# A change to a kernel

A Trainium2 kernel in raw Bass. Each change is traced through the code before it is run; then its result is given, and at the end why.

## The inputs

From the reference program:

~~~python
D_MODEL = 1024
BATCH = 1
SEQ = 512
DEPTH = 1
POOL_WIDTH = D_MODEL // 2
POOL_WINDOWS = (2, 4, 8, 16)
N_POOL_GROUPS = len(POOL_WINDOWS)
POOL_GROUP = POOL_WIDTH // N_POOL_GROUPS
HEAD_DIM = 64
N_HEADS = (D_MODEL // 2) // HEAD_DIM
N_KV = 2
HEADS_PER_KV = N_HEADS // N_KV
Q_WIDTH = N_HEADS * HEAD_DIM
KV_WIDTH = N_KV * HEAD_DIM
CMP_STRIDE = 16
CMP_BLOCK = 2 * CMP_STRIDE
CMP_HIDDEN = 4 * HEAD_DIM
SLC_BLOCK = 64
N_SELECT = 16
WINDOW = 512
Q_BLOCK = SLC_BLOCK
ALIBI_MAX = 8.0
MIX_SIZES = (POOL_WIDTH, Q_WIDTH, KV_WIDTH, KV_WIDTH, KV_WIDTH, KV_WIDTH, KV_WIDTH, KV_WIDTH, 3 * N_HEADS, 2 * D_MODEL)
MIX_IN = sum(MIX_SIZES)
V_SLOTS = (3, 5, 7)
D_FF = 2816
ALPHA = (2.0 * DEPTH) ** 0.25
BETA = (8.0 * DEPTH) ** -0.25
LN_EPS = 1e-5
NEG = -1e30
FORCE = 1e9
kernel_name = 'hybrid_pool_nsa_macaron_block'
~~~

The reference program's inputs, by name, type and shape:

~~~text
x: float32 [1, 512, 1024]
c: float32 [1, 1024]
ln_in_g: float32 [1024]
ln_in_b: float32 [1024]
w_ada: float32 [1, 1024, 9216]
b_ada: float32 [1, 9216]
ffn1_w_in: float32 [1, 1024, 5632]
ffn1_w_out: float32 [1, 2816, 1024]
ln1_g: float32 [1, 1024]
ln1_b: float32 [1, 1024]
w_mix_in: float32 [1, 1024, 3864]
pool_w: float32 [1, 4, 128, 128]
pool_scale: float32 [1, 512]
cmp_pos_k: float32 [1, 32, 64]
cmp_k_w1: float32 [1, 2048, 256]
cmp_k_w2: float32 [1, 256, 64]
cmp_pos_v: float32 [1, 32, 64]
cmp_v_w1: float32 [1, 2048, 256]
cmp_v_w2: float32 [1, 256, 64]
w_branch_a: float32 [1, 512, 1024]
w_branch_b: float32 [1, 512, 1024]
w_mix_out: float32 [1, 1024, 1024]
ln2_g: float32 [1, 1024]
ln2_b: float32 [1, 1024]
ffn2_w_in: float32 [1, 1024, 5632]
ffn2_w_out: float32 [1, 2816, 1024]
ln3_g: float32 [1, 1024]
ln3_b: float32 [1, 1024]
~~~

## The kernel

This version passes the check below. Parts that the changes do not touch are left out, as marked.

~~~python
import math
from contextlib import ExitStack
import numpy as np
import concourse.bass as bass
from concourse import mybir
F32 = mybir.dt.float32
F32R = mybir.dt.float32r
ALU = mybir.AluOpType
ACT = mybir.ActivationFunctionType
AX = mybir.AxisListType
P = 128
D = 1024
T = 512
KT = D // P
TT = T // P
F = 2816
FT = F // P
HEADS, HEAD = 8, 64
GROUPS = 2
HPG = HEADS // GROUPS
STRIDE = 16
N_CMP = T // STRIDE - 1
# ... lines 23 to 44 left out
C_BADA, C_LNG, C_LNB, C_PSCALE, C_C = 0, 72, 104, 136, 140
# ... lines 46 to 52 left out
TURN_BANK = [4, 5, 7]
# ... lines 54 to 57 left out
HALF = T // 2
GROUP = 4
LATE = {1: [7], 2: [5, 6, 7]}
GROUP_BANK = {1: [0, 1, 2, 3], 2: [2, 3, 4, 5]}
SUM_BANK = 6
ROW_BANK = {1: [7, 5], 2: [7, 1]}
LOW_BANK = {1: 4, 2: 0}
SUMS_AT, ROWS_AT = (4, 1), (13, 5)
Z0 = {1: 0, 2: 7, 3: 12}
ZH0 = {1: 0, 2: 2}
S0 = {1: 0, 2: 7, 3: 14}
QA0 = {1: 0, 2: 6, 3: 10}
Q0 = {1: 4, 2: 11, 3: 16}
LOW_DVE = [[0, 5], [0]]
LOW_POOL = [[k for k in range(KT) if k not in LOW_DVE[h]] for h in range(2)]
FIRST_LOADS = [("a", 0), ("p", 0), ("a", 1), ("p", 1), ("a", 2), ("a", 3), ("p", 2), ("a", 4), ("a", 5), ("p", 3),
# ... lines 74 to 80 stand in the diff
O_X = SBUF_BASE
O_HHI = O_X + 4 * KT * T
O_HLO = O_HHI + 4 * KT * T
O_RAW = O_HLO + 4 * KT * T
O_WHI = O_RAW + 2 * 4096
O_WLO = O_WHI + 4 * 4096
O_ADARAW = O_WLO + 4 * 4096
O_ACC = O_ADARAW + 3 * 2048
O_SCR = O_ACC + 3 * 4096
O_REGION = O_SCR + 4 * 2048
# ... lines 91 to 97 left out
def part(h):
    return slice(HALF * h, HALF * h + HALF)
# ... lines 100 to 106 left out
def build(nc, xT, cols, ada_w, ada1, ffn_in, ffn_out, mix_w, pool_w, branch_w, mixout_w,
          w1, w2, pos, ident_in, dist_in, cbias_in, cmask_in, icnt_in, out):
    with ExitStack() as ctx:
# ... lines 110 to 112 left out
        X = at("X", [P, KT, T], O_X)
        h_hi = at("h_hi", [P, KT, T], O_HHI, F32R)
        h_lo = at("h_lo", [P, KT, T], O_HLO, F32R)
# ... lines 116 to 120 left out
        scr = at("scr", [P, 4, T], O_SCR)
        hh = at("hh", [P, KT, T], O_ADARAW)
        hbuf = at("hbuf", [P, KT, T], O_REGION + 20480)
# ... lines 124 to 135 left out
        V = at("V", [P, 2, TT, P], R + 12288)
# ... lines 137 to 143 left out
        cbias = at("cbias", [P, TT, HEADS, N_CMP], R + 40960)
# ... lines 145 to 147 left out
        Pc = at("Pc", [P, TT, HEADS, CPAD], R + 51200)
        cmask = at("cmask", [P, TT, CPAD], R + 55296)
        G = at("G", [P, TT, 24], R + 55808)
# ... lines 151 to 159 left out
        tokens = at("tokens", [P, TT, D], O_HHI)
# ... lines 161 to 164 left out
        ident = at("ident", [P, P], o)
        ones = at("ones", [P, P], o + 512)
# ... lines 167 to 169 left out
        mod = at("mod", [P, 6, 8], o + 2432)
# ... lines 171 to 175 left out
        st = at("st", [P, 8, TT], o + 4352)
        colp = at("colp", [P, 24], o + 4480)
        inv = at("inv", [P, 4], o + 4576)
        assert o + 4592 <= 229376
        psum = ctx.enter_context(nc.psum_tensor("psum", [P, 8, T], F32))
        def bank(n, w=T):
            return psum[:, n, 0:w]
        def sem(name):
            return ctx.enter_context(nc.semaphore(name))
# ... lines 185 to 198 left out
        ada_used = sem("ada_used")
        ada_acc_start = sem("ada_acc_start")
        ada_cols = sem("ada_cols")
        ada_taken = sem("ada_taken")
        dve_chain = sem("dve_chain")
        act_chain = sem("act_chain")
        s_added = sem("s_added")
# ... lines 206 to 211 stand in the diff
        rows_copied = sem("rows_copied")
        pick_made = sem("pick_made")
        cpad_made = sem("cpad_made")
        x_summed = sem("x_summed")
        x_sums_taken = sem("x_sums_taken")
        x_stats = sem("x_stats")
        first_rows = sem("first_rows")
# ... lines 219 to 226 stand in the diff
        tokens_dve = sem("tokens_dve")
        turned_back = sem("turned_back")
        last_act = sem("last_act")
        last_dve = sem("last_dve")
        cmp_turned = sem("cmp_turned")
        cmp_hidden_T = sem("cmp_hidden_T")
        var_done = sem("var_done")
        std_done = sem("std_done")
        mod_ready = sem("mod_ready")
        scaled = sem("scaled")
        xhat_done = sem("xhat_done")
        h_made = sem("h_made")
        h_hi_done = sem("h_hi_done")
        h_split = sem("h_split")
# ... lines 241 to 248 left out
        z_done = sem("z_done")
# ... lines 250 to 300 left out
        ADA_CHUNK = {1: 2, "mix": 5, 2: 8}
# ... lines 302 to 310 left out
        def _(sp):
            def panel(p, src, width=1024, slot=None):
                need(sp, split_done, p - 1)
                sp.dma_start(raw[:, slot, 0:width], src).then_inc(raw_landed[slot], 16)
            def ada_unit(phase, step, q):
                u = ADA_BASE[phase] + N_ADA[phase] * step + q
                need(sp, ada_used, u - (2 if N_ADA[phase] == 6 else 1))
                col = (ADA_CHUNK[phase] + q // 2) * 1024 + (q % 2) * 512
                sp.dma_start(ada_raw[:, q % 3, :], ada_w[step, :, col:col + 512]).then_inc(
# ... lines 320 to 371 left out
            for i in range(4):
                sp.dma_start(X[:, 2 * i:2 * i + 2, :], xT[:, 2 * i:2 * i + 2, :]).then_inc(
# ... lines 374 to 399 left out
            def branch_panel(i):
                m, j = divmod(i, 3)
                if m < KT:
                    src = branch_w[m, :, :] if j == 2 else mix_w[k8 + 2 * m + j, :, :]
# ... lines 404 to 416 left out
            for m in range(KT):
# ... lines 418 to 421 left out
                sp.dma_start(out[m, :, :], X[:, m, :]).then_inc(out_stored, 16)
            sp.wait_ge(out_stored, 16 * KT)
        @block.gpsimd
        def _(gp):
            gp.memset(ones[:, :], 1.0).then_inc(memset_done, 1)
            gp.memset(cpad[:, :, :], 0.0).then_inc(memset_done, 1)
            gp.memset(inv[:, 0:2], 0.5 / D)
            gp.memset(inv[:, 2:4], 1.0 / D).then_inc(memset_done, 1)
            def split(p, slot):
                gp.wait_ge(split_hi, p + 1)
                gp.tensor_tensor(w_lo[:, slot, :], raw[:, slot % 2, :], w_hi[:, slot, :].bitcast(F32),
                                 ALU.subtract).then_inc(split_done, 1)
# ... lines 434 to 454 left out
            def normalize(u):
                for t in range(TT - 1):
# ... lines 457 to 461 left out
            def low(L, h, m):
                gp.wait_ge(h_hi_done, 8 + 16 * (L - 1) + 8 * h + m + 1)
                gp.tensor_tensor(h_lo[:, m, part(h)], hh[:, m, part(h)], h_hi[:, m, part(h)].bitcast(F32),
                                 ALU.subtract).then_inc(h_low_pool, 1)
# ... lines 466 to 493 left out
        def _(pe):
# ... lines 495 to 499 left out
            def panel_over_h(p, wslot, b, h_wait=None):
                pe.wait_ge(split_done, p + 1)
                for k in range(KT):
                    if h_wait is not None:
                        pe.wait_ge(h_split, h_wait + k + 1)
                    ins = product(bank(b), wslot, k, h_hi[:, k, :], h_lo[:, k, :], k == 0, k == KT - 1)
                ins.then_inc(panels_used, 1)
            def turn_modulation(s, b, taken):
                need(pe, ada_taken, taken)
                for m in range(8):
                    ins = pe.transpose(psum[:, b + m // 4, (m % 4) * P:(m % 4) * P + P],
                                       acc[:, s, m * P:(m + 1) * P], ident[:, :])
                ins.then_inc(ada_cols, 1)
            def first_modulation_rows(k):
# ... lines 514 to 517 left out
                if k >= 2:
                    pe.wait_ge(first_mod, k - 1)
# ... lines 520 to 524 left out
            def first_modulation_cols(k):
                b = 6 + k % 2
                pe.wait_ge(first_rows_taken, k + 1)
                for i in range(2):
                    ins = pe.matmul(psum[:, b, 2 * P + 2 * i:2 * P + 2 * i + 2], arow[:, k, P * i:P * i + P],
                                    ones[:, 0:2], start=True, stop=True)
                ins.then_inc(first_cols, 1)
            def first_norm():
                for m in range(KT):
# ... lines 534 to 536 left out
                    pe.matmul(psum[q:q + 32, 0, :], ones[:, 0:32], X[:, m, :], start=(m < 2), stop=(m >= 6))
                    pe.wait_ge(x_squared if m % 2 else sq_done, m // 2 + 1)
                    ins = pe.matmul(psum[64 + q:96 + q, 0, :], ones[:, 0:32], hbuf[:, m, :],
                                    start=(m < 2), stop=(m >= 6))
                ins.then_inc(x_summed, 1)
            def first_norm_columns():
                pe.wait_ge(pick_made, 5)
                pe.wait_ge(x_sums_taken, 1)
                for t in range(TT):
                    ins = pe.matmul(psum[:, 1, 2 * t:2 * t + 2], sqsum[:, t * P:(t + 1) * P], pick[:, :],
                                    start=True, stop=True)
                ins.then_inc(x_stats, 1)
            def first_norm_row(i):
                pe.wait_ge(stats_small, i + 1)
                for t in range(TT):
                    ins = pe.matmul(psum[:, 2 + i, t * P:(t + 1) * P], st[:, (0, 5)[i], t:t + 1].broadcast_to([P, P]),
# ... lines 553 to 561 stand in the diff
                    for m in tiles:
                        ins = pe.transpose(psum[:, 2 * t + m // 4, (m % 4) * P:(m % 4) * P + P],
# ... lines 564 to 577 stand in the diff
                            pe.wait_ge(var_done, 6)
                        turn(t, range(4 * half, 4 * half + 4)).then_inc(tokens_turned, 1)
                for m in range(KT):
                    half = m // 4
                    if m % 4 == 0:
                        pe.wait_ge(tokens_act, 2 * half + 2)
                        pe.wait_ge(tokens_dve, 2 * half + 2)
                    for t in range(TT):
                        ins = pe.transpose(psum[:, 2 * (m % 4) + half, t * P:(t + 1) * P],
                                           tokens[:, t, m * P:(m + 1) * P], ident[:, :])
                    ins.then_inc(turned_back, 1)
            def turned_sums(L, h):
                late = len(LATE[L])
                for i, added in enumerate((sum_half, q_half)):
                    pe.wait_ge(added, ZH0[L] + late * (h + 1))
                    for t in range(2):
                        to = HALF * i + P * t
                        ins = pe.transpose(psum[:, SUM_BANK, to:to + P], scr[:, i, HALF * h + P * t:HALF * h + P * t + P],
                                           ident[:, :])
                ins.then_inc(stats_ready, 1)
            def rows(L, h):
                pe.wait_ge(stats_small, 2 * L + h + 1)
                for i in range(2):
                    for t in range(2):
                        to = HALF * i + P * t
                        ins = pe.transpose(psum[:, ROW_BANK[L][h], to:to + P],
                                           st[:, (7, 6)[i], 2 * h + t:2 * h + t + 1].broadcast_to([P, P]), ident[:, :])
# ... lines 605 to 610 left out
            def group(L):
                p0 = (B_MIX, B_FFN2)[L - 1]
                for h in range(2):
                    for k in range(KT):
# ... lines 615 to 621 left out
                        for m in range(GROUP):
                            ins = product(psum[:, GROUP_BANK[L][m], part(h)], k // 2, GROUP * (k % 2) + m,
                                          h_hi[:, k, part(h)], h_lo[:, k, part(h)], k == 0, k == KT - 1)
# ... lines 625 to 628 left out
            def feed_forward(n):
# ... lines 630 to 635 left out
                if n == 1:
                    for i in range(FIRST * KT):
                        k, m = divmod(i, FIRST)
                        if m == 0:
                            pe.wait_ge(h_split, k + 1)
# ... lines 641 to 648 left out
                        ins = product(bank(m), (i // 8) % 4, i % 8, h_hi[:, k, :], h_lo[:, k, :], k == 0, k == KT - 1)
# ... lines 650 to 654 left out
                else:
                    group(2)
                    pe.wait_ge(xhat_done, 40)
                    for k in range(KT):
                        if k % 4 == 0:
                            pe.wait_ge(split_done, base + GROUP + k // 4 + 1)
                        for gu in range(2):
                            ins = product(bank(gu), k // 4, 2 * (k % 4) + gu, h_hi[:, k, :], h_lo[:, k, :],
# ... lines 663 to 673 left out
                zb = Z0[1 if n == 1 else 3]
                ada0 = 0 if n == 1 else 6
                def out_tiles(it):
                    for m4 in range(3 if it == 1 and n == 1 else 4):
# ... lines 678 to 680 left out
                        if not isinstance(it, int) or m >= 2:
                            pe.wait_ge(z_done, zb + m - 1)
# ... lines 683 to 696 left out
                if n == 1:
                    for h in range(2):
                        pe.wait_ge(z_done, 6 + h)
                        k = 0
                        for j, kn in enumerate(OUT_SPLIT):
                            if h == 0:
                                pe.wait_ge(split_done, ob + 21 + j + 1)
                            for kk in range(kn):
                                ins = product(psum[:, 5 - h, part(h)], 1 + j, kk, act_hi[:, k, part(h)],
                                              act_lo[:, k, part(h)], k == 0, k == FT - 1)
# ... lines 707 to 716 left out
            for i in range(WARM):
                pe.matmul(psum[:, 7, 0:P], ones[:, :], ones[:, :], start=True, stop=True)
            first_norm()
            first_norm_columns()
            first_modulation_rows(0)
            pe.wait_ge(ident_landed, 16)
            first_norm_row(0)
# ... lines 724 to 729 stand in the diff
                n = MIX8.index(name)
                if name in ("q1", "q2"):
                    pe.wait_ge(kv_blocks, 4 if name == "q1" else 8)
                elif n > KT:
                    pe.wait_ge(act_evac, n - 3)
                elif name == "u3":
                    pe.wait_ge(xhat_done, 24)
# ... lines 737 to 754 left out
            for t in range(TT):
                ins = pe.transpose(psum[:, 4, P * t:P * t + P], vT[:, 0, t * P:(t + 1) * P], ident[:, :])
# ... lines 757 to 760 left out
            for kt in range(HID_T):
                ins = pe.transpose(psum[:, 3, P * kt:P * kt + P], scr[:, 0, P * kt:P * kt + P], ident[:, :])
# ... lines 763 to 779 left out
            for t in range(TT):
                for j in range(HPG):
                    col = ((t % 2) * HPG + j) * 2 * N_CMP
                    ins = pe.matmul(psum[:, 6 + t // 2, col:col + 2 * N_CMP], qT[:, j, t * P:(t + 1) * P],
# ... lines 784 to 812 left out
            for t in range(TT):
# ... lines 814 to 826 left out
            for g in range(GROUPS):
                pe.wait_ge(poolout_split, g + 1)
                for t in range(TT):
# ... lines 830 to 839 left out
            def turn(u, i):
# ... lines 841 to 853 left out
                col = 0
# ... lines 855 to 925 left out
            for m in range(LATE[2][0]):
# ... lines 927 to 929 left out
                if m >= 2:
                    pe.wait_ge(z_done, Z0[2] + m - 1)
# ... lines 932 to 939 left out
            for h in range(2):
                for i, m in enumerate(LATE[2]):
                    p = B_MIXOUT + m
                    if h == 0 and i < 2:
                        pe.wait_ge(z_done, Z0[2] + m - 1)
# ... lines 945 to 948 left out
                    for k in range(KT):
                        ins = product(psum[:, (m + h) % 2, part(h)], p % 4, k, mixed_hi[:, k, part(h)],
                                      mixed_lo[:, k, part(h)], k == 0, k == KT - 1)
# ... lines 952 to 957 left out
        def _(act):
            chain = [0]
            def link(ins):
                chain[0] += 1
                ins.then_inc(act_chain, 1)
                act.wait_ge(act_chain, chain[0])
# ... lines 964 to 976 left out
            def square(L, m):
                act.wait_ge(z_done, Z0[L] + m + 1)
                if m >= 2:
                    act.wait_ge(q_added, QA0[L] + max(m - 2, 1))
                act.activation(scr[:, 2 + m % 2, :], X[:, m, :], ACT.Square).then_inc(sq_done, 1)
# ... lines 982 to 985 left out
            def norm():
# ... lines 987 to 990 left out
                def make_h(m):
                    act.wait_ge(xhat_done, m + 1)
                    act.wait_ge(first_mod, m + 1)
                    act.activation(hbuf[:, m, :], X[:, m, :], ACT.Identity,
                                   bias=mod[:, 1, m:m + 1], scale=mod[:, 0, m:m + 1]).then_inc(h_made, 1)
                def make_hi(m):
                    act.wait_ge(h_made, m)
# ... lines 998 to 1007 stand in the diff
                for m in range(KT):
                    for p in FIRST_SPLITS[m]:
                        split(p, p % 4, loads_of(p))
                        todo[0] += 1
                    if m + 1 < KT:
                        make_h(m + 1)
                        make_hi(m + 1)
# ... lines 1015 to 1019 left out
            def scale_x(L, m):
                act.wait_ge(xhat_done, (8, 24, 40)[L] if L else m + 1)
                act.activation(X[:, m, :], X[:, m, :], ACT.Identity,
                               bias=mod[:, 3, m:m + 1], scale=mod[:, 2, m:m + 1]).then_inc(x_scaled, 1)
            def square_half(L, i, h):
# ... lines 1025 to 1027 left out
                if m < KT - 1:
                    act.wait_ge(q_added, QA0[L] + m - 2)
                to = psum[:, ROW_BANK[L][h], 0:HALF] if m == KT - 1 else scr[:, 2 + m % 2, part(h)]
                act.activation(to, X[:, m, part(h)], ACT.Square).then_inc(sq_half, 1)
            def norm_halves(L):
# ... lines 1033 to 1038 left out
                def make_first(h):
                    act.wait_ge(xhat_done, 8 + 16 * (L - 1) + 8 * h + 1)
                    act.activation(h_hi[:, 0, part(h)], X[:, 0, part(h)], ACT.Identity,
                                   bias=mod[:, 1, 0:1], scale=mod[:, 0, 0:1]).then_inc(h_hi_done, 1)
                def make(h, m):
                    act.wait_ge(xhat_done, 8 + 16 * (L - 1) + 8 * h + m + 1)
                    to = psum[:, LOW_BANK[L], 0:HALF] if m in LOW_DVE[h] else hh[:, m, part(h)]
                    act.activation(to, X[:, m, part(h)], ACT.Identity,
                                   bias=mod[:, 1, m:m + 1], scale=mod[:, 0, m:m + 1]).then_inc(h_made, 1)
                    act.wait_ge(h_made, 7 + 14 * (L - 1) + 7 * h + m)
                    act.activation(h_hi[:, m, part(h)], to, ACT.Copy).then_inc(h_hi_done, 1)
# ... lines 1050 to 1077 left out
                    make(1, m)
                split_before(p0 + 2)
                if L == 1:
                    act.dma_start(cmask[:, :, :], cmask_in[:, :, :]).then_inc(mixc_landed, 16)
                    act.dma_start(dist[:, :], dist_in[:, :]).then_inc(mixc_landed, 16)
                for m in range(4):
                    scale_x(L, m)
                split_before(p0 + 3)
# ... lines 1086 to 1096 stand in the diff
                for half in range(2):
                    for t in TOKEN_ACT:
                        act.wait_ge(tokens_turned, 4 * half + t + 1)
                        act.activation(tokens[:, t, 512 * half:512 * half + 512], bank(2 * t + half), ACT.Identity,
                                       bias=st[:, 7, t:t + 1], scale=st[:, 5, t:t + 1]).then_inc(tokens_act, 1)
                act.wait_ge(mod_ready, 4)
                for m in LAST_ACT:
                    act.wait_ge(turned_back, m + 1)
                    act.activation(X[:, m, :], bank(2 * (m % 4) + m // 4), ACT.Identity,
                                   bias=mod[:, 3, m:m + 1], scale=mod[:, 2, m:m + 1]).then_inc(last_act, 1)
            def feed_forward(n):
                base, cb = in_base(n), chunk_base(n)
                def chunk(it, c2, b=None):
                    c = 2 * it + c2
                    if not (isinstance(c, int) and c == 0):
                        act.wait_ge(hidden_made, cb + c)
                        act.activation(act_hi[:, c - 1, :] if isinstance(c, int) else
                                       act_hi[:, bass.ds(c - 1, 1), :].rearrange("p o t -> p (o t)"),
                                       scr[:, 1 - c2, :], ACT.Copy).then_inc(act_hi_done, 1)
# ... lines 1116 to 1119 left out
                    act.activation(scr[:, c2, :], bank(2 * c2 if b is None else b), ACT.Tanh,
                                   scale=0.5).then_inc(tanh_done, 1)
# ... lines 1122 to 1149 left out
                act.activation(act_hi[:, FT - 1, :], scr[:, (FT - 1) % 2, :], ACT.Copy).then_inc(act_hi_done, 1)
            act.dma_start(colv[:, :], cols[:, :]).then_inc(cols_landed, 16)
            act.dma_start(ident[:, :], ident_in[:, :]).then_inc(ident_landed, 16)
            act.wait_ge(cols_landed, 16)
            act.activation(cact[:, :], colv[:, C_C:C_C + 8], ACT.Tanh, scale=0.5).then_inc(c_tanh, 1)
            act.preload_act_table(ACT.Sqrt)
            for m in range(0, KT, 2):
                act.wait_ge(x_landed[m // 2], 16)
                act.activation(hbuf[:, m, :], X[:, m, :], ACT.Square).then_inc(sq_done, 1)
# ... lines 1159 to 1173 left out
            def take_q(j):
                wait_used(taken(f"q{j}"))
                act.activation(qT[:, j, :], bank(MIX_BANK[f"q{j}"]), ACT.Copy, scale=HEAD ** -0.5).then_inc(act_evac, 1)
# ... lines 1177 to 1185 left out
            act.activation(vT[:, 0, :], bank(MIX_BANK["gate"]), ACT.Tanh, scale=0.5).then_inc(act_evac, 1)
# ... lines 1187 to 1194 left out
            sq = scr[:, 1, 0:256]
            act.activation(sq, hb, ACT.Square).then_inc(cmp_sq, 1)
            act.wait_ge(cmp_arg, 1)
            act.activation(sq, sq, ACT.Tanh, scale=GELU_A).then_inc(cmp_tanh, 1)
# ... lines 1199 to 1217 left out
            def take_turned(u, i):
# ... lines 1219 to 1224 left out
                src = bank(TURN_BANK[i % 3], w * len(heads)).rearrange("p (h c) -> p h c", c=w)
                act.activation(dst, src, ACT.Copy).then_inc(turned_act, 1)
# ... lines 1227 to 1236 left out
            for g in range(4):
                act.wait_ge(pool_mixed, g + 1) if g < 3 else act.wait_ge(panels_used, taken("poolw"))
                act.activation(pool_hi[:, g, :], bank(4 + g), ACT.Copy,
                               scale=colv[:, C_PSCALE + g:C_PSCALE + g + 1]).then_inc(poolout_hi, 1)
# ... lines 1241 to 1263 left out
            for m in range(KT):
                b = 4 * (m % 2)
                for q in range(2):
# ... lines 1267 to 1269 left out
                    act.activation(tab[:, m % 2, q, :], bank(b + q), ACT.Tanh, scale=0.5).then_inc(br_tanh, 1)
# ... lines 1271 to 1288 left out
        def _(dve):
            chain = [0]
            def link(ins):
                chain[0] += 1
                ins.then_inc(dve_chain, 1)
                dve.wait_ge(dve_chain, chain[0])
            summed = [0]
            def sums(L, m):
# ... lines 1297 to 1301 left out
                dve.wait_ge(z_done, Z0[L] + m + 1)
                a = X[:, 0, :] if m == 1 else scr[:, 0, :]
                dve.tensor_tensor(scr[:, 0, :], a, X[:, m, :], ALU.add).then_inc(s_added, 1)
            def squares(L, m):
                dve.wait_ge(sq_done, Q0[L] + m + 1)
                if m > 1:
                    dve.wait_ge(q_added, QA0[L] + m - 1)
                a = scr[:, 2, :] if m == 1 else scr[:, 1, :]
                dve.tensor_tensor(scr[:, 1, :], a, scr[:, 2 + m % 2, :], ALU.add).then_inc(q_added, 1)
            def modulation(b, chunk):
                for i in range(2):
                    ins = dve.tensor_reduce(colp[:, 4 * i:4 * i + 4],
                                            bank(b + i).rearrange("p (m c) -> p m c", c=P), AX.X, ALU.add)
                link(ins)
                dve.tensor_tensor(ada[:, 8 * chunk:8 * chunk + 8], colp[:, 0:8],
                                  colv[:, C_BADA + 8 * chunk:C_BADA + 8 * chunk + 8],
                                  ALU.add).then_inc(ada_taken, 1)
            def norm_columns(L):
                g = colv[:, C_LNG + 8 * L:C_LNG + 8 * L + 8]
                b = colv[:, C_LNB + 8 * L:C_LNB + 8 * L + 8]
                if L < 3:
                    sh = ada[:, 24 * L:24 * L + 8]
                    sc = ada[:, 24 * L + 8:24 * L + 16]
                    link(dve.tensor_scalar(mod[:, 5, :], sc, 1.0, None, ALU.add))
                    dve.scalar_tensor_tensor(mod[:, 0, :], mod[:, 5, :], -0.5, g, ALU.mult, ALU.mult)
                    link(dve.tensor_tensor(mod[:, 1, :], mod[:, 5, :], b, ALU.mult))
                    dve.tensor_scalar(mod[:, 2, :], g, -0.5 * ALPHA, None, ALU.mult)
                    dve.tensor_scalar(mod[:, 3, :], b, ALPHA, None, ALU.mult)
                    dve.tensor_tensor(mod[:, 1, :], mod[:, 1, :], sh, ALU.add).then_inc(mod_ready, 1)
                else:
                    dve.tensor_scalar(mod[:, 2, :], g, -0.5, None, ALU.mult)
                    dve.tensor_scalar(mod[:, 3, :], b, 1.0, None, ALU.mult).then_inc(mod_ready, 1)
            def first_norm():
                stats = psum[:, 1, :]
                dve.wait_ge(x_stats, 1)
                dve.tensor_copy(st[:, 0, :], stats[:, 0:2 * TT:2]).then_inc(stats_small, 1)
                dve.wait_ge(stats_small, 1)
                link(dve.tensor_tensor(st[:, 2, :], stats[:, 0:2 * TT:2], st[:, 0, :], ALU.mult))
                link(dve.tensor_tensor(stats[:, 16:20], stats[:, 1:2 * TT:2], st[:, 2, :], ALU.subtract))
                dve.tensor_scalar(stats[:, 20:24], stats[:, 16:20], 0.0, EPS, ALU.max, ALU.add).then_inc(var_done, 1)
                dve.wait_ge(std_done, 1)
                link(dve.reciprocal(st[:, 6, :], stats[:, 24:28]))
                link(dve.tensor_tensor(stats[:, 28:32], stats[:, 20:24], st[:, 6, :], ALU.mult))
                link(dve.tensor_tensor(stats[:, 32:36], stats[:, 28:32], st[:, 6, :], ALU.mult))
# ... lines 1346 to 1362 stand in the diff
                link(dve.tensor_tensor(st[:, 6, :], st[:, 5, :], st[:, 5, :], ALU.mult))
                link(dve.tensor_tensor(st[:, 6, :], st[:, 6, :], st[:, 3, :], ALU.mult))
                dve.scalar_tensor_tensor(st[:, 5, :], st[:, 6, :], 3.0, st[:, 5, :], ALU.subtract,
                                         ALU.mult).then_inc(stats_small, 1)
            def late_bank(L, i, h):
                return 5 - h if L == 1 else (LATE[L][i] + h) % 2
            def late_part(L, i):
                m = LATE[L][i]
# ... lines 1371 to 1373 left out
                dve.tensor_tensor(scr[:, 0, :], scr[:, 0, :], X[:, m, :], ALU.add).then_inc(s_added, 1)
            def late_tile(L, i, h):
# ... lines 1376 to 1383 left out
                dve.scalar_tensor_tensor(X[:, m, part(h)], psum[:, late_bank(L, i, h), part(h)], mod[:, 4, m:m + 1],
                                         X[:, m, part(h)], ALU.mult, ALU.add).then_inc(z_half, 1)
            def late_sum(L, i, h):
# ... lines 1387 to 1389 left out
                dve.scalar_tensor_tensor(scr[:, 0, part(h)], psum[:, late_bank(L, i, h), part(h)], mod[:, 4, m:m + 1],
                                         scr[:, 0, part(h)], ALU.mult, ALU.add).then_inc(sum_half, 1)
            def late_square(L, i, h):
# ... lines 1393 to 1397 left out
                else:
                    dve.wait_ge(q_added, QA0[L] + LATE[L][0] - 1)
                src = psum[:, ROW_BANK[L][h], 0:HALF] if m == KT - 1 else scr[:, 2 + m % 2, part(h)]
                dve.tensor_tensor(scr[:, 1, part(h)], src, scr[:, 1, part(h)], ALU.add).then_inc(q_half, 1)
            def variance(L, h):
                ts = slice(2 * h, 2 * h + 2)
                stats = psum[:, ROW_BANK[L][h], 0:16]
                dve.wait_ge(stats_ready, 2 * (L - 1) + h + 1)
                dve.wait_ge(q_half, ZH0[L] + len(LATE[L]) * (h + 1))
                link(dve.tensor_reduce(stats[:, 0:4].rearrange("p (i t) -> p i t", i=2),
                                       bank(SUM_BANK).rearrange("p (i t c) -> p i t c", i=2, c=P), AX.X, ALU.add))
                link(dve.tensor_scalar(st[:, 7, ts], stats[:, 0:2], 1.0 / D, None, ALU.mult))
                link(dve.scalar_tensor_tensor(st[:, 2, ts], stats[:, 0:2], 1.0 / D, st[:, 7, ts], ALU.mult, ALU.mult))
                link(dve.scalar_tensor_tensor(stats[:, 6:8], stats[:, 2:4], 1.0 / D, st[:, 2, ts],
                                              ALU.mult, ALU.subtract))
                dve.tensor_scalar(stats[:, 8:10], stats[:, 6:8], 0.0, EPS, ALU.max, ALU.add).then_inc(var_done, 1)
            def factor(L, h):
# ... lines 1415 to 1417 left out
                link(dve.reciprocal(st[:, 5, ts], stats[:, 10:12]))
                link(dve.tensor_tensor(stats[:, 12:14], stats[:, 8:10], st[:, 5, ts], ALU.mult))
                link(dve.tensor_tensor(stats[:, 14:16], stats[:, 12:14], st[:, 5, ts], ALU.mult))
                dve.scalar_tensor_tensor(st[:, 6, ts], stats[:, 14:16], 3.0, st[:, 5, ts], ALU.subtract,
                                         ALU.mult).then_inc(stats_small, 1)
            def normalize(L, h, m):
# ... lines 1424 to 1426 left out
                dve.tensor_tensor(X[:, m, part(h)], X[:, m, part(h)], psum[:, b, 0:HALF], ALU.subtract).then_inc(scaled, 1)
                dve.wait_ge(scaled, n)
                dve.tensor_tensor(X[:, m, part(h)], X[:, m, part(h)], psum[:, b, HALF:], ALU.mult).then_inc(xhat_done, 1)
            def first_h(L, h):
                dve.wait_ge(mod_ready, L + 1)
                dve.wait_ge(xhat_done, 8 + 16 * (L - 1) + 8 * h + 1)
                link(dve.tensor_scalar(psum[:, LOW_BANK[L] if h else SUM_BANK, 0:HALF], X[:, 0, part(h)],
                                       mod[:, 0, 0:1], mod[:, 1, 0:1], ALU.mult, ALU.add))
            def low(L, h, k):
                dve.wait_ge(h_hi_done, 8 + 16 * (L - 1) + 8 * h + k + 1)
                src = psum[:, SUM_BANK if k == 0 and h == 0 else LOW_BANK[L], 0:HALF]
                dve.tensor_tensor(h_lo[:, k, part(h)], src, h_hi[:, k, part(h)].bitcast(F32),
                                  ALU.subtract).then_inc(h_low_dve, 1)
# ... lines 1440 to 1486 left out
            def last_tokens():
                dve.wait_ge(stats_small, 2 * 3 + 2)
# ... lines 1489 to 1497 left out
                for m in range(KT):
                    if m not in LAST_ACT:
                        dve.wait_ge(turned_back, m + 1)
                        dve.tensor_scalar(X[:, m, :], bank(2 * (m % 4) + m // 4), mod[:, 2, m:m + 1],
                                          mod[:, 3, m:m + 1], ALU.mult, ALU.add).then_inc(last_dve, 1)
            def ada_unit(phase, step, q):
# ... lines 1504 to 1512 left out
                else:
                    dve.wait_ge(ada_used, u - N_ADA[phase] + 1)
                    dve.scalar_tensor_tensor(a, ada_raw[:, q % 3, :], sc, a, ALU.mult, ALU.add).then_inc(ada_used, 1)
            def feed_forward(n):
                base, cb = in_base(n), chunk_base(n)
                def lo(c, b):
# ... lines 1519 to 1524 left out
                    dve.tensor_tensor(lo_, scr[:, b, :], hi.bitcast(F32), ALU.subtract).then_inc(act_split, 1)
                def chunk(it, c2, with_ada, b=None):
# ... lines 1527 to 1531 left out
                    dve.scalar_tensor_tensor(scr[:, c2, :], scr[:, c2, :], 1.0, bank(b0),
                                             ALU.add, ALU.mult).then_inc(gated, 1)
# ... lines 1534 to 1541 left out
                    dve.tensor_tensor(scr[:, c2, :], scr[:, c2, :], bank(b0 + 1), ALU.mult).then_inc(hidden_made, 1)
# ... lines 1543 to 1556 left out
            def residual(L, gate_chunk, factor, used):
# ... lines 1558 to 1560 left out
                tiles = LATE[L][0] if L < 3 else KT
                for m in range(tiles):
# ... lines 1563 to 1567 left out
                    if m == 0:
                        dve.wait_ge(ada_taken, cols0 + 1)
                        link(dve.tensor_scalar(mod[:, 4, :], ada[:, 8 * gate_chunk:8 * gate_chunk + 8], factor,
# ... lines 1571 to 1577 left out
                    dve.scalar_tensor_tensor(X[:, m, :], bank(y_bank + m % 2), mod[:, 4, m:m + 1], X[:, m, :],
                                             ALU.mult, ALU.add).then_inc(z_done, 1)
# ... lines 1580 to 1582 left out
                if L < 3:
                    squares(L, tiles - 1)
            dve.memset(pick[:, :], 0.0).then_inc(pick_made, 1)
            dve.wait_ge(pick_made, 1)
            for q in range(4):
                dve.memset(pick[32 * q:32 * q + 1, q // 2:q // 2 + 1], 1.0 / D).then_inc(pick_made, 1)
            dve.wait_ge(c_tanh, 1)
            link(dve.scalar_tensor_tensor(cact[:, :], cact[:, :], 1.0, colv[:, C_C:C_C + 8], ALU.add, ALU.mult))
# ... lines 1591 to 1594 left out
            link(dve.tensor_scalar(first_b[:, :], colv[:, C_BADA + 8:C_BADA + 16], 1.0, None, ALU.add))
            link(dve.tensor_scalar(mod[:, 4, :], g0, -0.5, None, ALU.mult))
            dve.tensor_scalar(mod[:, 2, :], g0, -0.5 * ALPHA, None, ALU.mult)
            dve.tensor_scalar(mod[:, 3, :], b0, ALPHA, None, ALU.mult).then_inc(mod_ready, 1)
            for m in range(1, KT, 2):
                dve.wait_ge(x_landed[m // 2], 16)
                dve.tensor_tensor(hbuf[:, m, :], X[:, m, :], X[:, m, :], ALU.mult).then_inc(x_squared, 1)
            dve.wait_ge(x_summed, 1)
            dve.tensor_copy(sqsum[:, :], bank(0)).then_inc(x_sums_taken, 1)
            def first_columns(k):
                dve.wait_ge(first_cols, k + 1)
                shift_, scale_ = psum[:, 6 + k % 2, 2 * P:2 * P + 1], psum[:, 6 + k % 2, 2 * P + 2:2 * P + 3]
                link(dve.scalar_tensor_tensor(mod[:, 5, k:k + 1], scale_, first_b[:, k:k + 1], b0[:, k:k + 1],
                                              ALU.add, ALU.mult))
                dve.scalar_tensor_tensor(mod[:, 0, k:k + 1], scale_, first_b[:, k:k + 1], mod[:, 4, k:k + 1],
                                         ALU.add, ALU.mult)
                dve.scalar_tensor_tensor(mod[:, 1, k:k + 1], shift_, colv[:, C_BADA + k:C_BADA + k + 1],
# ... lines 1612 to 1618 stand in the diff
                    dve.wait_ge(rows_ready, 1)
                else:
                    dve.wait_ge(rows_copied, 2)
                dve.tensor_tensor(X[:, m, :], X[:, m, :], scr[:, 2, :] if m else bank(2),
                                  ALU.subtract).then_inc(scaled, 1)
# ... lines 1624 to 1644 stand in the diff
            ob1 = B_FFN1 + IN_PANELS
            residual(1, 2, 0.25, lambda m: ob1 + 3 * m + 3)
            norm_halves(1)
            def taken(name):
                return B_MIX + MIX.index(name) + 1
            dve.wait_ge(h_low_pool, low_ready(1, 1, 7)[1])
            for i in range(4):
# ... lines 1652 to 1656 left out
            for kv, name in enumerate(("kc", "vc")):
                dve.wait_ge(panels_used, B_MIX + GROUP)
                for half in range(2):
                    for r in range(2):
                        for g in range(GROUPS):
                            src = psum[64 * g:64 * g + 64, kv, r:T:2].rearrange("p (n i) -> p i n", i=8)
# ... lines 1663 to 1666 left out
                            ins = dve.tensor_tensor(dst, src, pp, ALU.add)
                            if r == 1:
                                ins.then_inc(kv_blocks, 1)
            for g, w in enumerate(WINDOWS):
# ... lines 1671 to 1675 left out
                link(dve.tensor_tensor(s[:, 1:528], u[:, 1:528], u[:, 0:527], ALU.add))
                step = 2
                cur, oth = s, scr[:, 2:4, :].rearrange("p a t -> p (a t)")
                while step < w:
                    lo_ = 2 * step - 1
                    link(dve.tensor_tensor(oth[:, lo_:528], cur[:, lo_:528], cur[:, lo_ - step:528 - step], ALU.add))
# ... lines 1682 to 1685 left out
                link(dve.scalar_tensor_tensor(s[:, 16:528], cur[:, 16:528], 1.0 / w, u[:, 16:528],
                                              ALU.mult, ALU.subtract))
                dve.tensor_tensor(s[:, 16:32], head, u[:, 16:32], ALU.subtract).then_inc(pool_delta, 1)
                if g >= 1:
                    dve.wait_ge(pool_hi_done, g)
                    dve.tensor_tensor(pool_lo[:, g - 1, :], pads[:, 2 + (g - 1) % 2, 16:528],
                                      pool_hi[:, g - 1, :].bitcast(F32), ALU.subtract).then_inc(pool_split, 1)
            dve.wait_ge(pool_hi_done, 4)
            dve.tensor_tensor(pool_lo[:, 3, :], pads[:, 3, 16:528],
                              pool_hi[:, 3, :].bitcast(F32), ALU.subtract).then_inc(pool_split, 1)
            hb = psum[:, 2, 0:256]
            sq = scr[:, 1, 0:256]
            dve.wait_ge(cmp_sq, 1)
            link(dve.tensor_scalar(sq, sq, GELU_B, 1.0, ALU.mult, ALU.add))
# ... lines 1700 to 1702 left out
            dve.scalar_tensor_tensor(scr[:, 0, 0:256], sq, 1.0, hb, ALU.add, ALU.mult).then_inc(cmp_act, 1)
# ... lines 1704 to 1716 left out
            dve.tensor_scalar(G[:, :, :], gt, 0.5, 0.5, ALU.mult, ALU.add).then_inc(gates_taken, 1)
            Pv = Pc[:, :, :, 0:N_CMP]
            dve.wait_ge(mixc_landed, 16 * 5)
            for t in range(TT):
                dve.wait_ge(cmp_scored, t // 2 + 1)
                col = (t % 2) * HEADS * N_CMP
                src = psum[:, 6 + t // 2, col:col + HEADS * N_CMP].rearrange("p (j g n) -> p g j n", g=2, n=N_CMP)
                last = dve.tensor_tensor(Pc[:, t, :, 0:N_CMP].rearrange("p (g j) n -> p g j n", g=2), src,
                                         cbias[:, t, :, :].rearrange("p (g j) n -> p g j n", g=2), ALU.add)
            link(last)
            link(dve.tensor_reduce(cst[:, 0, :], Pv, AX.X, ALU.max))
            def over_blocks(v):
                return v.rearrange("p (h o) -> p h o", o=1).broadcast_to([P, TT * HEADS, N_CMP])
            Pm = Pc[:, :, :, :].rearrange("p t h n -> p (t h) n")[:, :, 0:N_CMP]
            dve.tensor_tensor(Pm, Pm, over_blocks(cst[:, 0, :]), ALU.subtract).then_inc(cmp_shifted, 1)
            def shift(u, t):
# ... lines 1733 to 1739 left out
                for hd in range(2):
                    n = 8 * u + 2 * t + hd
                    dve.tensor_tensor_reduce(Pr[:, u % 2, hd, P_OFF[t]:P_OFF[t] + w], bank(b + hd, w),
                                             abias[j % 2][:, hd, T - w:T], -1.0, 1e30, ALU.add, ALU.min,
                                             nmax[:, n:n + 1]).then_inc(shifted, 1)
            def scales(u, part):
# ... lines 1746 to 1760 left out
            def take_turned(u, i):
# ... lines 1762 to 1767 left out
                src = bank(TURN_BANK[i % 3], w * len(heads)).rearrange("p (h c) -> p h c", c=w)
                dve.tensor_copy(dst, src).then_inc(turned_dve, 1)
            def take_heads(j):
                dve.wait_ge(o_hi_done, j + 1)
                dve.tensor_tensor(o_lo[:, j, :], bank(O_BANK), o_hi[:, j, :].bitcast(F32),
                                  ALU.subtract).then_inc(o_split, 1)
# ... lines 1774 to 1786 left out
            for g in range(4):
                dve.wait_ge(poolout_hi, g + 1)
                dve.scalar_tensor_tensor(pool_lo[:, g, :], bank(4 + g), colv[:, C_PSCALE + g:C_PSCALE + g + 1],
                                         pool_hi[:, g, :].bitcast(F32), ALU.mult, ALU.subtract).then_inc(poolout_split, 1)
# ... lines 1791 to 1812 left out
            def mixed_lo_part(m):
                dve.wait_ge(br_hi, m + 1)
                dve.tensor_tensor(mixed_lo[:, m, :], tab[:, m % 2, 0, :], mixed_hi[:, m, :].bitcast(F32),
                                  ALU.subtract).then_inc(br_split, 1)
            for m in range(KT):
# ... lines 1818 to 1821 left out
                for q in range(2):
                    dve.wait_ge(br_tanh, 2 * m + q + 1)
                    dve.scalar_tensor_tensor(tab[:, m % 2, q, :], tab[:, m % 2, q, :], 1.0, bank(b + 2 + q),
                                             ALU.add, ALU.mult).then_inc(br_gated, 1)
                dve.wait_ge(br_gated, 2 * m + 2)
                dve.tensor_tensor(tab[:, m % 2, 0, :], tab[:, m % 2, 0, :], tab[:, m % 2, 1, :],
                                  ALU.add).then_inc(br_mixed, 1)
# ... lines 1829 to 1902 left out
    ins = {}
    for name in arrays:
        arrays[name] = np.ascontiguousarray(arrays[name])
        ins[name] = nc.dram_tensor(f"in_{name}", arrays[name].shape, F32, kind="ExternalInput").ap()
# ... lines 1907 to 1912 left out
~~~

## The check

Each version is built for the chip and then run in the instruction-level simulator with its race detector on. The run must end, and the outputs must be finite and agree with the reference within bounds. A version can fail by a data race, a semaphore race, a deadlock, NaN or inf, wrong values, a read of memory that it has not written, or a refusal by the build. The simulator fills memory that was never written with NaN and refuses most reads of bytes that still belong to an earlier tile.

## Change 1, to the kernel above

~~~diff
--- before.py
+++ after.py
@@ -74,7 +74,7 @@
                ("a", 6), ("a", 7), ("p", 4), ("p", 5), ("p", 6)]
 FIRST_SPLITS = [[1], [2], [3], [4], [], [5], [6], []]
 AHEAD = 2
-WARM = 10
+WARM, WARM_AGAIN = 10, 5
 TOKEN_ACT = [1, 3]
 LAST_ACT = [0, 2, 4, 6]
 SBUF_BASE = 16512
@@ -206,6 +206,8 @@
         q_added = sem("q_added")
         sq_done = sem("sq_done")
         x_squared = sem("x_squared")
+        h0_made = sem("h0_made")
+        h0_hi = sem("h0_hi")
         stats_ready = sem("stats_ready")
         stats_small = sem("stats_small")
         rows_ready = sem("rows_ready")
@@ -219,8 +221,9 @@
         first_rows_taken = sem("first_rows_taken")
         first_cols = sem("first_cols")
         first_mod = sem("first_mod")
-        last_turned = sem("last_turned")
-        mean_squared = sem("mean_squared")
+        last_columns = sem("last_columns")
+        sq_last = sem("sq_last")
+        q_last = sem("q_last")
         tokens_turned = sem("tokens_turned")
         shift_made = sem("shift_made")
         tokens_act = sem("tokens_act")
@@ -553,9 +556,9 @@
                                     ident[:, :], start=True, stop=True)
                 ins.then_inc(rows_ready, 1)
             def last_norm():
-                def columns(col, src):
-                    for t in range(TT):
-                        ins = pe.matmul(psum[:, 6, col + 2 * t:col + 2 * t + 2], src[:, t * P:(t + 1) * P], inv[:, 2:4],
+                def columns(b, col, src, tiles=range(TT)):
+                    for t in tiles:
+                        ins = pe.matmul(psum[:, b, col + 2 * t:col + 2 * t + 2], src[:, t * P:(t + 1) * P], inv[:, 2:4],
                                         start=True, stop=True)
                     return ins
                 def turn(t, tiles):
@@ -564,14 +567,12 @@
                                            X[:, m, t * P:(t + 1) * P], ident[:, :])
                     return ins
                 pe.wait_ge(s_added, S0[3] + 6)
-                columns(0, scr[:, 0, :])
+                columns(6, 0, scr[:, 0, :]).then_inc(stats_ready, 1)
                 pe.wait_ge(z_done, Z0[3] + 8)
-                for b in (5, 7):
-                    for t in range(TT):
-                        ins = pe.transpose(psum[:, b, t * P:(t + 1) * P], X[:, KT - 1, t * P:(t + 1) * P], ident[:, :])
-                    ins.then_inc(last_turned, 1)
-                pe.wait_ge(q_added, QA0[3] + 6)
-                columns(2 * TT, scr[:, 1, :]).then_inc(stats_ready, 1)
+                columns(7, 0, X[:, KT - 1, :]).then_inc(last_columns, 1)
+                for h in range(2):
+                    pe.wait_ge(q_last, h + 1)
+                    columns(6, 2 * TT, scr[:, 1, :], (2 * h, 2 * h + 1)).then_inc(last_columns, 1)
                 for half in range(2):
                     for t in range(TT):
                         if half == 0 and t == 3:
@@ -724,6 +725,8 @@
             first_modulation_cols(0)
             first_norm_row(1)
             first_modulation_rows(1)
+            for i in range(WARM_AGAIN):
+                pe.matmul(psum[:, 1, 0:P], ones[:, :], ones[:, :], start=True, stop=True)
             feed_forward(1)
             pidx = {name: B_MIX + i for i, name in enumerate(MIX)}
             def k8_panel(name):
@@ -998,10 +1001,12 @@
                     act.activation(h_hi[:, m, :], hbuf[:, m, :], ACT.Copy).then_inc(h_hi_done, 1)
                 act.wait_ge(scaled, 1)
                 act.activation(scr[:, 2, :], bank(2), ACT.Copy).then_inc(rows_copied, 1)
+                act.wait_ge(first_mod, 1)
+                for h in range(2):
+                    act.wait_ge(h0_made, h + 1)
+                    act.activation(h_hi[:, 0, part(h)], psum[:, 4 + h, part(h)], ACT.Identity,
+                                   bias=mod[:, 1, 0:1]).then_inc(h_hi_done if h else h0_hi, 1)
                 act.wait_ge(xhat_done, 1)
-                act.wait_ge(first_mod, 1)
-                act.activation(h_hi[:, 0, :], X[:, 0, :], ACT.Identity,
-                               bias=mod[:, 1, 0:1], scale=mod[:, 0, 0:1]).then_inc(h_hi_done, 1)
                 act.activation(scr[:, 3, :], bank(3), ACT.Copy).then_inc(rows_copied, 1)
                 first_row(1)
                 todo[0] = 1
@@ -1086,11 +1091,10 @@
                 for m in range(4, KT):
                     scale_x(L, m)
             def last_norm():
-                act.wait_ge(last_turned, 1)
+                act.wait_ge(z_done, Z0[3] + 8)
                 act.wait_ge(q_added, QA0[3] + 6)
-                act.activation(scr[:, 3, :], bank(5), ACT.Square).then_inc(sq_done, 1)
-                act.wait_ge(stats_small, 2 * 3 + 1)
-                act.activation(st[:, 2, :], st[:, 0, :], ACT.Square).then_inc(mean_squared, 1)
+                for h in range(2):
+                    act.activation(scr[:, 3, part(h)], X[:, KT - 1, part(h)], ACT.Square).then_inc(sq_last, 1)
                 act.wait_ge(var_done, 6)
                 act.activation(st[:, 4, :], st[:, 3, :], ACT.Sqrt).then_inc(std_done, 1)
                 act.wait_ge(shift_made, 1)
@@ -1346,17 +1350,18 @@
                 dve.scalar_tensor_tensor(st[:, 5, :], stats[:, 32:36], 3.0, st[:, 6, :], ALU.subtract,
                                          ALU.mult).then_inc(stats_small, 1)
             def last_norm():
-                dve.wait_ge(last_turned, 2)
-                link(dve.tensor_reduce(st[:, 1, :], bank(7).rearrange("p (t c) -> p t c", c=P), AX.X, ALU.add))
                 dve.wait_ge(stats_ready, 5)
-                dve.scalar_tensor_tensor(st[:, 0, :], st[:, 1, :], 1.0 / D, psum[:, 6, 0:2 * TT:2], ALU.mult,
-                                         ALU.add).then_inc(stats_small, 1)
-                dve.wait_ge(sq_done, Q0[3] + 8)
-                link(dve.tensor_reduce(st[:, 6, :], scr[:, 3, :].rearrange("p (t c) -> p t c", c=P), AX.X, ALU.add))
-                link(dve.scalar_tensor_tensor(st[:, 1, :], st[:, 6, :], 1.0 / D, psum[:, 6, 2 * TT:4 * TT:2],
-                                              ALU.mult, ALU.add))
-                dve.wait_ge(mean_squared, 1)
-                link(dve.tensor_tensor(st[:, 3, :], st[:, 1, :], st[:, 2, :], ALU.subtract))
+                link(dve.tensor_copy(st[:, 1, :], psum[:, 6, 0:2 * TT:2]))
+                for h in range(2):
+                    dve.wait_ge(sq_last, h + 1)
+                    dve.tensor_tensor(scr[:, 1, part(h)], scr[:, 1, part(h)], scr[:, 3, part(h)],
+                                      ALU.add).then_inc(q_last, 1)
+                dve.wait_ge(last_columns, 1)
+                dve.tensor_tensor(st[:, 0, :], st[:, 1, :], psum[:, 7, 0:2 * TT:2], ALU.add).then_inc(stats_small, 1)
+                dve.wait_ge(stats_small, 2 * 3 + 1)
+                link(dve.tensor_tensor(st[:, 2, :], st[:, 0, :], st[:, 0, :], ALU.mult))
+                dve.wait_ge(last_columns, 3)
+                link(dve.tensor_tensor(st[:, 3, :], psum[:, 6, 2 * TT:4 * TT:2], st[:, 2, :], ALU.subtract))
                 dve.tensor_scalar(st[:, 3, :], st[:, 3, :], 0.0, EPS, ALU.max, ALU.add).then_inc(var_done, 1)
                 dve.wait_ge(std_done, 6)
                 link(dve.reciprocal(st[:, 5, :], st[:, 4, :]))
@@ -1612,7 +1617,7 @@
                                          mod[:, 5, k:k + 1], ALU.add, ALU.add).then_inc(first_mod, 1)
             def first_low(L, k):
                 dve.wait_ge(h_hi_done, 8 * L + k + 1)
-                dve.tensor_tensor(h_lo[:, k, :], hbuf[:, k, :] if k else bank(5), h_hi[:, k, :].bitcast(F32),
+                dve.tensor_tensor(h_lo[:, k, :], hbuf[:, k, :], h_hi[:, k, :].bitcast(F32),
                                   ALU.subtract).then_inc(h_split, 1)
             def first_tile(m):
                 if m == 0:
@@ -1624,21 +1629,30 @@
                 if m == 0:
                     first_columns(0)
                     dve.wait_ge(rows_ready, 2)
+                    dve.wait_ge(scaled, 1)
+                    dve.wait_ge(first_mod, 1)
+                    for h in range(2):
+                        dve.scalar_tensor_tensor(psum[:, 4 + h, part(h)], X[:, 0, part(h)], mod[:, 0, 0:1],
+                                                 psum[:, 3, part(h)], ALU.mult, ALU.mult).then_inc(h0_made, 1)
+                    for h in range(2):
+                        dve.wait_ge(h_hi_done if h else h0_hi, 1)
+                        ins = dve.scalar_tensor_tensor(h_lo[:, 0, part(h)], psum[:, 4 + h, part(h)], mod[:, 1, 0:1],
+                                                       h_hi[:, 0, part(h)].bitcast(F32), ALU.add, ALU.subtract)
+                    ins.then_inc(h_split, 1)
                 dve.wait_ge(scaled, m + 1)
                 dve.tensor_tensor(X[:, m, :], X[:, m, :], scr[:, 3, :] if m else bank(3),
                                   ALU.mult).then_inc(xhat_done, 1)
             first_norm()
             first_tile(0)
-            dve.wait_ge(xhat_done, 1)
-            dve.wait_ge(first_mod, 1)
-            link(dve.tensor_scalar(bank(5), X[:, 0, :], mod[:, 0, 0:1], mod[:, 1, 0:1], ALU.mult, ALU.add))
-            first_low(0, 0)
             first_tile(1)
             first_columns(1)
+            first_low(0, 1)
+            first_tile(2)
             for m in range(1, KT):
-                if m + 1 < KT:
-                    first_tile(m + 1)
-                first_low(0, m)
+                if m > 1:
+                    if m + 1 < KT:
+                        first_tile(m + 1)
+                    first_low(0, m)
                 if m + 1 < KT:
                     first_columns(m + 1)
             feed_forward(1)
~~~

### Trace

1. Hunks in order.
- `WARM, WARM_AGAIN = 10, 5`.
- New semaphores `h0_made`, `h0_hi`, `last_columns`, `sq_last`, `q_last`; `last_turned` and `mean_squared` go.
- PE `last_norm`: `columns` takes a bank and tiles. The transposes of X tile 7 into banks 5 and 7 become column sums in bank 7, and the squares' columns go to bank 6 by halves.
- PE start: five matmuls into bank 1, columns 0:128.
- ACT first norm: h_hi tile 0 now comes from banks 4 and 5 by halves, before the wait on `xhat_done`.
- ACT `last_norm`: squares X tile 7 by halves into `scr[:, 3]`.
- DVE `last_norm`: adds halves into `scr[:, 1]`; the mean and variance are formed from columns.
- DVE `first_low`, `first_tile` and the opening order: h0 through banks 4 and 5, and `first_low(0, 1)` before `first_tile(2)`.

2. Bank 1 warm-up. Can PE overwrite `stats = psum[:, 1, :]` while DVE or ACT uses it? The new matmuls follow `first_norm_row(1)`, which holds at `pe.wait_ge(stats_small, i + 1)` with i=1. The second increment sits on the instruction that last reads `stats[:, 32:36]`. ACT's square root in that bank precedes `dve.wait_ge(std_done, 1)`. All uses are over. The next writer is PE itself, with `k == 0` as start, which clears the bits of the bank. Operand `ones` was already used by WARM.

3. DVE h0 writes. After `first_columns(0)` and `rows_ready` 2, the lines `dve.wait_ge(scaled, 1)` and `dve.wait_ge(first_mod, 1)` cover its own writes of X tile 0, mod 0 and mod 1. For h=0 it writes bank 4 columns 0:256, for h=1 bank 5 columns 256:512. Inputs are X (SBUF), a pointer scalar and `psum[:, 3, part(h)]`: a single PSUM tensor, where the Trainium skill's PSUM page allows at most one. The output is fp32. Legal.

4. ACT against DVE in those banks. ACT half 0 waits `h0_made` 1 and reads bank 4 while DVE writes bank 5; half 1 waits `h0_made` 2. DVE waits `h0_hi` 1 before reading bank 4, when ACT may be reading bank 5, and `h_hi_done` 1 before reading bank 5. No bank is shared at any moment. ACT's copy of bank 2 follows `scaled` 1, after DVE's read of it.

5. Counts. `h_hi_done if h else h0_hi` gives `h_hi_done` one increment for tile 0, as before. `h_split` gets one, on the second h_lo instruction. DVE is strict FIFO, so that completion covers half 0 too. Cycle? ACT needs `scaled`, `first_mod` and `h0_made`, all issued before DVE's waits on ACT. None.

6. Arithmetic of tile 0: (X·mod0)·bank3, then plus mod1 in ACT's bias with scale 1. h_lo is `(psum + mod1) - h_hi`. Equal to the old value except for rounding.

7. Bank 3 looks dangerous: `h_split` 1 now arrives before DVE's `X * bank(3)` for m=0, and PE's first-pass products go to `bank(m)`. Can PE write bank 3 during that read? The PE lines around this product are left out. However, in the old code too, ACT's `act.activation(scr[:, 3, :], bank(3), ACT.Copy)` came after `h_hi_done` and was not implied by `h_split` 1. So a passing PE stream that writes bank 3 needed some wait implying that ACT copy. That copy still stands behind `act.wait_ge(xhat_done, 1)`, which follows the DVE read. Any such wait therefore covers DVE as well. The same ACT wait keeps the DVE and ACT reads of bank 3 apart.

8. Banks 4 and 5 against PE: a product for k=0 waits on `h_split` 1, after the DVE reads of both, and ACT's reads are implied through `h0_hi` and `h_hi_done`. Earlier users: WARM uses bank 7, modulation columns 6 and 7, statistics 0 to 3. The row lines of `first_modulation_rows` are left out.

9. New DVE order: `first_tile(1)`, `first_columns(1)`, `first_low(0, 1)`, `first_tile(2)`. `first_low(0, 1)` waits on `h_hi_done` 2. ACT must pass `rows_copied` 2, `first_row(1)`, split 1, then `make_h(1)` with `xhat_done` 2 and `first_mod` 2; both are already issued by DVE. Nothing visible there needs tile 2. The loop: m=1 does only `first_columns(2)`; m=2 does `first_tile(3)`, `first_low(0, 2)`, `first_columns(3)`; m=7 does `first_low(0, 7)`. Every tile is made once, and `h_split` reaches 8.
Source for k≥1 is `hbuf`, as before; k=0 is never passed now.

10. Last norm, PE side. `s_added` 20 means scr 0 holds tiles 0 to 6. The columns in bank 6 raise `stats_ready` to 5 (four came from the two half norms). DVE copies bank 6 0:8:2 into st 1. Does PE's next bank 6 write collide with that copy? It waits `q_last` 1, which DVE raises after the linked copy. In between PE writes only bank 7. `z_done` 20 covers tile 7.

11. ACT squares: `q_added` 16 means six adds, so scr 3's last reader (m=5) is done. DVE waits `sq_last` h+1, which also carries the order of its own last `scr[:, 1]` write, because ACT waited `q_added` 16. ACT writes half 1 while DVE reads half 0: disjoint bytes. PE reads columns 0:256 of scr 1 for tiles 0 and 1 after `q_last` 1, and 256:512 for tiles 2 and 3 after `q_last` 2, so it never meets DVE's write.

12. DVE reads bank 7 after `last_columns` 1, when PE can be writing only banks 6, 0, 2 and 4. It reads bank 6 after `last_columns` 3. PE goes on to transposes in banks 0, 2 and 4, then waits `var_done` 6 before t=3 (bank 6), and bank 7 comes in half 1. `var_done` counts 1+4+1=6, after both reads. Bank 5 no longer has an ACT reader.

13. Values: `inv[:, 2:4]` is 1/D, so the mean is the columns of tiles 0–6 plus tile 7, and the second moment is the columns of all eight squares. Variance subtracts st 2 = mean², linked. `stats_small` 7 is waited for before st 0 is read; the final one is 8, as `last_tokens` expects. `sq_done` loses its last increment, and the only printed wait on it, `Q0[3] + 8`, is removed too. Each column matmul starts fresh and nothing accumulates across groups, so the bank-wide clearing of bits described on the PSUM page does no harm.

14. WAR on X tile 7: ACT's and PE's reads precede the final DVE write, through `sq_last`, `q_last` and `turned_back`. Net three more semaphores; the total is not printed.

15. Weighing: no fault was found. The riskiest access is DVE's `X * bank(3)` after `h_split` 1. It is held by `act.wait_ge(xhat_done, 1)` in front of the ACT copy that PE has to await, with PE's own wait unseen. Forecast: the version passes, with a bank 3 race as the remaining risk.

Verdict before the run: it passes the check (chance of passing: 86 in 100).

### Result

The version passed the check. It also gave the right result on a Trainium2 chip.

## Why change 1 passed

A near version failed with a data race:

~~~text
PsumBankConflict: PSUM bank conflict (core 0): Activation READ(psum) and the earlier DVE WRITE(psum) both use PSUM bank 5, partitions 0-31, and nothing orders them: the earlier instruction is DVE instruction #31 and engine Activation is only synchronized with DVE instructions through #30.
[cut]
~~~

From that version to this one:

~~~diff
--- before.py
+++ after.py
@@ -727,5 +727,5 @@
             first_modulation_rows(1)
             for i in range(WARM_AGAIN):
-                pe.matmul(psum[:, 4, 0:P], ones[:, :], ones[:, :], start=True, stop=True)
+                pe.matmul(psum[:, 1, 0:P], ones[:, :], ones[:, :], start=True, stop=True)
             feed_forward(1)
             pidx = {name: B_MIX + i for i, name in enumerate(MIX)}
@@ -1005,6 +1005,7 @@
                 for h in range(2):
                     act.wait_ge(h0_made, h + 1)
-                    act.activation(h_hi[:, 0, part(h)], psum[:, 5, part(h)], ACT.Identity,
+                    act.activation(h_hi[:, 0, part(h)], psum[:, 4 + h, part(h)], ACT.Identity,
                                    bias=mod[:, 1, 0:1]).then_inc(h_hi_done if h else h0_hi, 1)
+                act.wait_ge(xhat_done, 1)
                 act.activation(scr[:, 3, :], bank(3), ACT.Copy).then_inc(rows_copied, 1)
                 first_row(1)
@@ -1632,9 +1633,9 @@
                     dve.wait_ge(first_mod, 1)
                     for h in range(2):
-                        dve.scalar_tensor_tensor(psum[:, 5, part(h)], X[:, 0, part(h)], mod[:, 0, 0:1],
+                        dve.scalar_tensor_tensor(psum[:, 4 + h, part(h)], X[:, 0, part(h)], mod[:, 0, 0:1],
                                                  psum[:, 3, part(h)], ALU.mult, ALU.mult).then_inc(h0_made, 1)
                     for h in range(2):
                         dve.wait_ge(h_hi_done if h else h0_hi, 1)
-                        ins = dve.scalar_tensor_tensor(h_lo[:, 0, part(h)], psum[:, 5, part(h)], mod[:, 1, 0:1],
+                        ins = dve.scalar_tensor_tensor(h_lo[:, 0, part(h)], psum[:, 4 + h, part(h)], mod[:, 1, 0:1],
                                                        h_hi[:, 0, part(h)].bitcast(F32), ALU.add, ALU.subtract)
                     ins.then_inc(h_split, 1)
~~~

The easiest break is the handover of tile 0. ACT begins half 0 at `act.wait_ge(h0_made, h + 1)` with h=0, while DVE may still be writing half 1. What keeps them apart is the bank index: DVE writes `psum[:, 4 + h, part(h)]` and ACT reads the same expression, so half 0 lies in bank 4 and half 1 in bank 5. On the way back, `dve.wait_ge(h_hi_done if h else h0_hi, 1)` keeps DVE's read of each bank behind ACT's.

The near version put both halves in `psum[:, 5, part(h)]`. Disjoint columns do not help: the PSUM page makes two engines collide per bank and quadrant. The message fits: ACT is ordered only through DVE #30, and the bank 5 write is #31. These are likely the half 0 and half 1 products; the message does not name the lines.

The near version also lacked `act.wait_ge(xhat_done, 1)` before ACT's copy of `bank(3)`, although DVE's `X[:, m, :]` times `bank(3)` for m=0 reads that bank. By the page's rule two reads collide as well; no run shows this one alone (not run). The passing version has the wait.

In the last norm, `last_columns` and `q_last` keep PE's columns apart from DVE's reads of banks 6 and 7.

The trace in hindsight. The forecast was right. Step 4 decided it: ACT and DVE never hold bank 4 or bank 5 together. Step 7 closed the reads of bank 3 with `act.wait_ge(xhat_done, 1)`. One sentence of step 12 is too wide: ACT's square no longer reads bank 5, but ACT still reads it for m=6 in the `LAST_ACT` loop, behind `act.wait_ge(turned_back, m + 1)`. Recounted: `stats_ready` 5, `z_done` 20, `q_added` 16, `var_done` 6, `stats_small` 8, and a net three more semaphores.

Steps 7 and 8 rested on left-out PE lines: the wait before a product into bank 3, and the bank of the modulation rows. Step 14 left the semaphore total open. The pass settles these for the build and the simulator; the right result on the chip is one run's evidence.

To carry over. When a tile handed between DVE and ACT through PSUM is split into halves so that one engine starts early, check that the halves lie in different banks, since disjoint columns of one bank still collide. Check too which wait separates the two engines' reads of a shared row bank.
